# A change to a kernel

A Trainium2 kernel in raw Bass for eight cores. Each change is traced through the code before it is run; then its result is given, and at the end why.

## The inputs

From the reference program:

~~~python
D_MODEL = 2048
BATCH = 4
SEQ = 2048
DEPTH = 1
D_MIX = D_MODEL
D_RET = D_MIX // 2
D_S5 = D_MIX - D_RET
RET_HEADS = 4
RET_HEAD_DIM = D_RET // RET_HEADS
RET_CHUNK = 128
S5_GROUP = 16
S5_GROUPS = D_S5 // S5_GROUP
S5_STATE = 64
S5_DT_MIN = 0.001
S5_DT_MAX = 0.1
D_FF = -(-8 * D_MODEL // (3 * 256)) * 256
N_PROJ = 4 * D_RET + D_S5
ROPE_BASE = 10000.0
EPS = 1e-6
def setup_inputs(seed: int = 0) -> dict:
    key = jax.random.key(seed)
    ks = jax.random.split(key, 24)
    f32 = jnp.float32
    def nrm(k, shape, scale):
        return jax.random.normal(k, shape, f32) * scale
    n_idx = jnp.arange(S5_STATE, dtype=f32)
    x = nrm(ks[0], (BATCH, SEQ, D_MODEL), 1.0)
    c = nrm(ks[1], (BATCH, D_MODEL), 1.0)
    w_ada = nrm(ks[2], (DEPTH, D_MODEL, 6 * D_MODEL), D_MODEL ** -0.5)
    b_ada = nrm(ks[3], (DEPTH, 6 * D_MODEL), 0.01)
    norm1_w = 1.0 + nrm(ks[4], (DEPTH, D_MODEL), 0.02)
    w_in = nrm(ks[5], (DEPTH, D_MODEL, N_PROJ), D_MODEL ** -0.5)
    ret_norm_w = 1.0 + nrm(ks[6], (DEPTH, D_RET), 0.02)
    s5_a_re = -0.5 + nrm(ks[7], (DEPTH, S5_GROUPS, S5_STATE), 0.01)
    s5_a_im = math.pi * n_idx + nrm(ks[8], (DEPTH, S5_GROUPS, S5_STATE), 0.01)
    s5_log_step = jax.random.uniform(ks[9], (DEPTH, S5_GROUPS), f32,
                                     math.log(S5_DT_MIN), math.log(S5_DT_MAX))
    s5_b_re = nrm(ks[10], (DEPTH, S5_GROUPS, S5_STATE, S5_GROUP), (2 * S5_GROUP) ** -0.5)
    s5_b_im = nrm(ks[11], (DEPTH, S5_GROUPS, S5_STATE, S5_GROUP), (2 * S5_GROUP) ** -0.5)
    s5_c_re = nrm(ks[12], (DEPTH, S5_GROUPS, S5_GROUP, S5_STATE), 0.5)
    s5_c_im = nrm(ks[13], (DEPTH, S5_GROUPS, S5_GROUP, S5_STATE), 0.5)
    s5_d = nrm(ks[14], (DEPTH, S5_GROUPS, S5_GROUP), 1.0)
    w_glu = nrm(ks[15], (DEPTH, D_S5, D_S5), D_S5 ** -0.5)
    b_glu = nrm(ks[16], (DEPTH, D_S5), 0.01)
    w_out = nrm(ks[17], (DEPTH, D_MIX, D_MODEL), D_MIX ** -0.5)
    norm2_w = 1.0 + nrm(ks[18], (DEPTH, D_MODEL), 0.02)
    w_gate_up = nrm(ks[19], (DEPTH, D_MODEL, 2 * D_FF), D_MODEL ** -0.5)
    w_down = nrm(ks[20], (DEPTH, D_FF, D_MODEL), D_FF ** -0.5)
    final_norm_w = 1.0 + nrm(ks[21], (D_MODEL,), 0.02)
    return {'x': x, 'c': c, 'w_ada': w_ada, 'b_ada': b_ada, 'norm1_w': norm1_w,
            'w_in': w_in, 'ret_norm_w': ret_norm_w,
            's5_a_re': s5_a_re, 's5_a_im': s5_a_im, 's5_log_step': s5_log_step,
            's5_b_re': s5_b_re, 's5_b_im': s5_b_im, 's5_c_re': s5_c_re, 's5_c_im': s5_c_im,
            's5_d': s5_d, 'w_glu': w_glu, 'b_glu': b_glu, 'w_out': w_out,
            'norm2_w': norm2_w, 'w_gate_up': w_gate_up, 'w_down': w_down,
            'final_norm_w': final_norm_w}
~~~

## The kernel

This version passes the check below. Parts that the changes do not touch are left out, as marked.

~~~python
import collections
import numpy as np
import concourse.bass as bass
import concourse.mybir as mybir
from concourse.bass_utils import run_bass_kernel_spmd
F32 = mybir.dt.float32
BF16 = mybir.dt.bfloat16
AF = mybir.ActivationFunctionType
ALU = mybir.AluOpType
AX = mybir.AxisListType
D = 2048
NT = 1024
# ... lines 13 to 19 left out
RING = [("A", a) for a in range(8)] + [
    ("U", 0), ("A", 8), ("KV", 0), ("A", 9), ("KV", 1), ("A", 10), ("U", 1), ("A", 11), ("KV", 2), ("A", 12), ("KV", 3), ("A", 13),
    ("QK", 0), ("A", 14), ("VG", 0), ("A", 15), ("GLU", 0), ("A", 16), ("QK", 1), ("A", 17), ("VG", 1), ("A", 18),
    ("QK", 2), ("A", 19), ("VG", 2), ("A", 20), ("QK", 3), ("A", 21), ("VG", 3), ("A", 22), ("A", 23),
    ("WO", 0), ("WO", 1), ("WO", 2), ("WO", 3)]
SLOT = {tile: q for q, tile in enumerate(RING)}
class Names:
    pass
def declare(nc):
# ... lines 29 to 31 left out
    d.xm = din("xm", [NT, D]); d.xp = din("xp", [NP, D])
    d.pmask = din("pmask", [128, 1]); d.cT = din("cT", [128, 16])
    d.w_ada = din("w_ada", [24, 128, 8192]); d.b_ada = din("b_ada", [1, 6 * D]); d.b_adaT = din("b_adaT", [128, 96])
    d.n1w = din("n1w", [128, 16]); d.n2w = din("n2w", [128, 16]); d.fnw = din("fnw", [1, D])
# ... lines 36 to 44 left out
    d.ident = din("ident", [128, 128]); d.tri = din("tri", [128, 128])
# ... lines 46 to 50 left out
    d.out = nc.dram_tensor("out", [NT, D], F32, kind="ExternalOutput").ap()
# ... lines 52 to 55 left out
class Map:
    def __init__(self, nc, base):
        self.nc, self.at = nc, base
    def __call__(self, name, shape, dt=F32):
        n = int(np.prod(shape[1:])) * (2 if dt == BF16 else 4)
        off = self.at
        self.at = off + -(-n // 32) * 32
        assert self.at <= 229344, (name, self.at)
        return self.nc.alloc_sbuf_tensor_at(name, list(shape), dt, offset=off)
def place(nc):
    t = Names()
    m = Map(nc, 16512)
    t.identb = m("identb", [128, 128], BF16)
    t.a2 = m("a2", [128, 16]); t.sh2 = m("sh2", [128, 16])
    t.ssq = m("ssq", [128, 16]); t.rstd = m("rstd", [128, 16])
# ... lines 71 to 79 left out
    t.cT = m("cT_sb", [128, 16]); t.condb = m("condb", [128, 16], BF16)
# ... lines 81 to 83 left out
    t.crep = m("crep", [128, 16, 128], BF16)
    zone = m.at
    t.hp = m("hp", [128, 16, NP], BF16); t.hm = m("hm", [128, 16, NT], BF16)
    ring = m.at
    t.ring = [m(f"ring{i}", [128, 8192], BF16) for i in range(3)]
# ... lines 89 to 94 left out
    m = Map(nc, x)
    t.xs = [m(f"xs{i}", [128, D]) for i in range(2)]; t.xn = [m(f"xn{i}", [128, D], BF16) for i in range(2)]
    t.junk = m("junk", [128, D], BF16)
    assert m.at <= y
    m = Map(nc, y)
    t.Are, t.Aim, t.dtt, t.ar, t.ph, t.cre, t.cim, t.tA, t.tB, t.tC, t.tD = [m("s5_" + n, [128, 32]) for n in "Are Aim dtt ar ph cre cim tA tB tC tD".split()]
    t.E = m("s5_E", [128, 17, 32])
    vb = m.at
    t.eA, t.eF, t.mag, t.PWre, t.PWim = [m("s5_" + n, [128, 17, 32]) for n in "eA eF mag PWre PWim".split()]
    t.Bre, t.Bim, t.Cre, t.Cim, t.Crn, t.bbre, t.bbim, t.tE = [m("s5_" + n, [128, 32, 16]) for n in "Bre Bim Cre Cim Crn bbre bbim tE".split()]
    t.pb = [m(f"pb{i}", [128, 4, 9, 16]) for i in range(2)]
    t.Bst = [m(f"Bst{r}", [128, 4, 8, 16], BF16) for r in range(2)]
    t.CLb = [[m(f"CLb{r}{i}", [128, 4, 9, 16], BF16) for r in range(2)] for i in range(2)]
# ... lines 108 to 113 stand in the diff
    t.ssmg = m("ssmg", [128, 8, NT], BF16); t.stateb = m("stateb", [128, 4, 512], BF16)
    heads = m.at
    t.iota = m("iota_sb", [128, 256])
    t.cosp = [m(f"cosp{i}", [128, 128]) for i in range(2)]; t.sinp = [m(f"sinp{i}", [128, 128]) for i in range(2)]
    t.cosC = [m(f"cosC{i}", [128, 256]) for i in range(3)]; t.sinC = [m(f"sinC{i}", [128, 256]) for i in range(3)]
    t.frac = m("frac", [128, 256]); t.fabs = m("fabs", [128, 256]); t.prod = m("prod", [128, 256]); t.turn = m("turn", [128, 256])
    t.m1 = m("m1", [128, 2, 256]); t.m2 = m("m2", [128, 2, 256]); t.w = m("w_s5", [128, 2, 256]); t.r = m("r_s5", [128, 2, 256])
    t.m3 = m("m3", [128, 2, 128]); t.m4 = m("m4", [128, 2, 128])
    t.sp = [m(f"sprev{i}", [128, 2, 128], BF16) for i in range(2)]
# ... lines 123 to 126 left out
    m = Map(nc, y)
    t.mixT = m("mixT", [128, 8, NT], BF16)
    m = Map(nc, heads)
    t.g1bc = m("g1bc", [128, D]); t.g2bc = m("g2bc", [128, D])
# ... lines 131 to 134 left out
    m = Map(nc, x)
# ... lines 136 to 139 left out
    m = Map(nc, zone)
# ... lines 141 to 145 left out
    m = Map(nc, zone)
    t.xres = m("xres", [128, 8, D])
    place_ffn(nc, t, fixb, ring, x, y, heads)
    t.b = [nc.alloc_psum_tensor(f"bank{i}", [128, 512], F32) for i in range(8)]
    return t
def place_ffn(nc, t, fixb, ring, x, y, heads):
    wo = [ring + 16384 * (SLOT["WO", i] % 3) for i in range(3)]
    tail = Map(nc, heads + 16384)
    t.h2T = [tail(f"h2T{i}", [128, NT], BF16) for i in range(12)]
    crep = Map(nc, t.crep_at)
    t.h2T += [crep(f"h2T{i}", [128, NT], BF16) for i in range(12, 14)]
    m = Map(nc, wo[1])
# ... lines 158 to 160 left out
    m = Map(nc, wo[0])
    t.wgu += [m(f"wgu{i}", [128, 2, 16, 128], BF16) for i in range(1, 3)]
    m = Map(nc, wo[2])
    t.act = [m(f"act{i}", [128, NT], BF16) for i in range(8)]
    m = Map(nc, heads)
    t.act += [m(f"act{i}", [128, NT], BF16) for i in range(8, 12)]
    m = Map(nc, x + 16384)
    t.dw = [m(f"dw{i}", [128, 512]) for i in range(2)]
    t.xn2 = [m(f"xn2_{i}", [128, D], BF16) for i in range(2)]
    assert m.at <= y
    m = Map(nc, x + 18432)
    t.sgb = [m(f"sgb{i}", [128, 512], BF16) for i in range(2)]
    t.act += [m(f"act{i}", [128, NT], BF16) for i in range(12, 16)]
    m = Map(nc, y + 18432)
    t.act.append(m("act16", [128, NT], BF16))
    assert m.at <= heads
    m = Map(nc, fixb)
    t.act.append(m("act17", [128, NT], BF16))
    assert m.at <= t.crep_at
    wd = [Map(nc, x), Map(nc, y)]
    t.wd = [m(f"wd{i}", [128, 18, 512], BF16) for i, m in enumerate(wd)]
    wl = [Map(nc, x), Map(nc, y)]
    t.wl = [wl[i % 2](f"wl{i}", [128, 8, 512], BF16) for i in range(4)]
    m = Map(nc, heads + 16384)
    t.fnw = m("fnw_sb", [128, D]); t.ob = [m(f"ob{i}", [128, D]) for i in range(2)]
    m = Map(nc, y + 16384)
    t.junk2 = m("junk2", [128, D], BF16)
    m = Map(nc, t.crep_at)
# ... lines 189 to 195 stand in the diff
    "pe_qk rot rot_out pe_vg vg pe_sc scv sca pe_out gst gmv gsr grs yn rtok pe_rt mix "
    "pe_glu sgl ms "
    "pe_wo wm xo n2_sq n2_sr n2_rs n2_xn n2_tr n2_h n2_hv mod2 "
    "pe_gu sl act dmul pe_dn xd fsq fsr frs fob"
).split()
class Sems(collections.namedtuple("Sems", SEM_NAMES)):
    pass
def semaphores(nc):
    s = Sems(*[nc.alloc_semaphore(n) for n in SEM_NAMES])
    def slots(name, k):
        return [nc.alloc_semaphore(f"{name}{i}") for i in range(k)]
    s.d_ring = slots("d_ring", 3); s.d_xs = slots("d_xs", 3); s.d_st = slots("d_st", 2); s.d_mat = slots("d_mat", 2)
# ... lines 208 to 219 left out
def consumed(s, q):
    kind, i = RING[q]
    if kind == "A":
        return s.pe_ada, i + 1
    if kind == "U":
# ... lines 225 to 234 left out
def landed(e, s, kind, i):
    q = SLOT[kind, i]
    e.wait_ge(s.d_ring[q % 3], 16 * (q // 3 + 1))
    return q % 3
def run(kind, first, n):
    return [(kind, first + i) for i in range(n)]
PROJ = (run("U", 0, 16) + run("A", 8, 1) + run("KV", 0, 8) + run("A", 9, 1) + run("KV", 8, 8) + run("A", 10, 1)
        + run("U", 16, 16) + run("A", 11, 1) + run("KV", 16, 8) + run("A", 12, 1) + run("KV", 24, 8) + run("A", 13, 1)
        + run("QK", 0, 8) + run("A", 14, 1) + run("VG", 0, 8) + run("A", 15, 1) + run("GLU", 0, 16) + run("A", 16, 1)
        + run("QK", 8, 8) + run("A", 17, 1) + run("VG", 8, 8) + run("A", 18, 1) + run("QK", 16, 8) + run("A", 19, 1)
        + run("VG", 16, 8) + run("A", 20, 1) + run("QK", 24, 8) + run("A", 21, 1) + run("VG", 24, 8) + run("A", 22, 2)
# ... lines 246 to 248 left out
def proj_free(e, s, r):
# ... lines 250 to 252 left out
    if kind == "U":
        e.wait_ge(s.u, i + 1)
    elif kind == "KV":
        e.wait_ge(s.vp, i + 1)
        e.wait_ge(s.krot, 2 * i + 2)
    elif kind == "QK":
        e.wait_ge(s.rot, 2 * i + 2)
    elif kind == "VG":
        e.wait_ge(s.vg, 2 * i + 2)
    elif kind == "GLU":
        e.wait_ge(s.sgl, i + 1)
    elif kind == "A":
        e.wait_ge(s.ada, i + 1)
    else:
        e.wait_ge(s.wm, i + 1)
# ... lines 268 to 274 stand in the diff
            return half, r - base
    return None, None
PIECES = [(b, 128 * b, min(512, 1024 - 128 * b)) for b in range(8)] + [(b, 128 * b + 512, 512 - 128 * b) for b in range(4)]
POFF = [sum(1024 - 128 * x for x in range(b)) for b in range(8)]
def ffn_tile(i):
    part = 0
    while i >= 4 * PARTS[part] + 32:
        i -= 4 * PARTS[part] + 32
        part += 1
    return part, i
def ffn_index(part, j):
    return sum(4 * n + 32 for n in PARTS[:part]) + j
def down_tile(part, q):
    return (q // 4, q % 4) if part == 2 else (q % 8, q // 8)
def strided(x):
    return x.rearrange("(c i) f -> i c f", i=8)
def sp_program(nc, d, t, s):
    e = nc.sync
    e.dma_start(out=t.cT[:], in_=d.cT[:]).then_inc(s.d_c, 16)
    def tokens(i):
# ... lines 295 to 301 stand in the diff
    tokens(1); tokens(2)
# ... lines 303 to 311 stand in the diff
        i = cc % 2
        e.wait_ge(s.clb, 2 * cc + 2)
        for r in range(2):
            e.dma_start(out=d.cls[cc, :, r, :].rearrange("p (a b) -> p a b", a=4), in_=t.CLb[i][r][:, :, 0:8, :].rearrange("p a e c -> p a (e c)")).then_inc(s.d_st[i], 16)
# ... lines 316 to 325 stand in the diff
        if cc >= 2:
            e.wait_ge(s.pe_y, 4 * (cc - 1))
        else:
            e.wait_ge(s.tz, 2)
        e.dma_start(out=t.w1[i][:], in_=d.w1s[cc].rearrange("p (a r n) -> p a r n", a=4, r=2)).then_inc(s.d_mat[i], 16)
        e.dma_start(out=t.cl[i][:], in_=d.cls[cc].rearrange("p r (a b) -> p r a b", a=4)).then_inc(s.d_mat[i], 16)
        for k in range(8):
            e.dma_start(out=t.T[i][16 * k:16 * k + 16, :, 0:(k + 1) * 16], in_=d.ks[cc, :, :, (7 - k) * 16:128]).then_inc(s.d_mat[i], 16)
    def rotary(n):
# ... lines 335 to 356 left out
    for x, seg, sem in ((t.g1bc, 2, s.d_g1), (t.g2bc, 5, s.d_g2)):
        e.dma_start(out=x[:], in_=d.b_ada[0:1, seg * D:(seg + 1) * D].partition_broadcast(128)).then_inc(sem, 16)
# ... lines 359 to 361 left out
    for tt in (0, 1, 2, 4, 5, 6, 7, 3):
# ... lines 363 to 368 left out
        e.dma_start(out=t.xres[:, tt, :], in_=strided(d.xm)[tt]).then_inc(s.d_xres[tt], 16)
# ... lines 370 to 376 left out
def pool_program(nc, d, t, s):
    e = nc.gpsimd
    src = {"A": d.w_ada, "U": d.w_u, "KV": d.w_kv, "QK": d.w_qk, "VG": d.w_vg, "WO": d.w_out}
    def load(q):
        if q >= 3:
            sem, n = consumed(s, q - 3)
            e.wait_ge(sem, n)
        kind, i = RING[q]
        if kind == "A":
            seg, cg = ADA[i]
            w = d.w_ada[seg * 4 + cg]
# ... lines 388 to 398 stand in the diff
    e.wait_ge(s.p_dve, P_PW)
    pb = Chain(e, s.pbk)
    def c_powers(cc):
        k = slice(4 * cc, 4 * cc + 4)
        def C(x):
            return x[:, k, :].unsqueeze(2).to_broadcast([128, 4, 9, 16])
        def W(x):
            return x[:, 8:17, k].rearrange("p e k -> p k e").unsqueeze(3).to_broadcast([128, 4, 9, 16])
        x, y = t.pb
        if cc >= 2:
            e.wait_ge(s.pe_prep, 3 * (cc - 2) + 3)
            e.wait_ge(s.d_st[cc % 2], 64 * (cc // 2))
        if cc:
            e.wait_ge(s.clb, 2 * cc)
        pb(e.tensor_tensor(x[:], C(t.Cre), W(t.PWre), op=ALU.mult))
        pb(e.tensor_tensor(y[:], C(t.Cim), W(t.PWim), op=ALU.mult)); pb.sync()
        e.tensor_tensor(t.CLb[cc % 2][0][:], x[:], y[:], op=ALU.subtract).then_inc(s.clb, 1)
        e.wait_ge(s.clb, 2 * cc + 1)
# ... lines 417 to 435 stand in the diff
            e.wait_ge(s.pe_st, n - 2)
        e.tensor_tensor(t.kp[n % 3][:, 0, :], t.ra[:, 0, :], t.rb[:, 1, :], op=ALU.subtract).then_inc(s.kp, 1)
        e.tensor_tensor(t.kp[n % 3][:, 1, :], t.ra[:, 1, :], t.rb[:, 0, :], op=ALU.add).then_inc(s.kp, 1)
    def previous_states(k):
        e.wait_ge(s.m34, 2 * k + 2)
        if k >= 2:
            e.wait_ge(s.pe_y, k - 1)
        e.tensor_tensor(t.sp[k % 2][:, 0, :], t.m3[:, 0, :], t.m4[:, 1, :], op=ALU.subtract).then_inc(s.sprev, 1)
        e.tensor_tensor(t.sp[k % 2][:, 1, :], t.m3[:, 1, :], t.m4[:, 0, :], op=ALU.add).then_inc(s.sprev, 1)
# ... lines 445 to 457 left out
        half, n = s5_slot(r)
# ... lines 459 to 464 left out
        half, n = s5_slot(r)
# ... lines 466 to 475 left out
    for r in range(MAIN):
# ... lines 477 to 481 left out
        if kind == "U" and i % 16 == 15 or kind == "KV" and i % 8 == 7:
            load(q); load(q + 1)
# ... lines 484 to 510 left out
    for i in range(3):
        load(q); load(q + 1)
        q += 2
    for h in range(1, 4):
# ... lines 515 to 517 left out
        load(q); load(q + 1); load(q + 2); load(q + 3)
        q += 4
    gate(3)
    while q < len(RING):
        load(q)
# ... lines 523 to 552 left out
def pe_program(nc, d, t, s):
# ... lines 554 to 556 left out
    def ada(r, a):
        bank = r % 3 if a >= 8 else a % 2
        if a >= 8:
            proj_free(e, s, r)
        elif a >= 2:
            e.wait_ge(s.ada, a - 1)
        w = t.ring[landed(e, s, "A", a)]
        for kc in range(16):
            ins = e.matmul(t.b[bank][:], t.crep[:, kc, :], w[:, kc * 512:(kc + 1) * 512], start=(kc == 0), stop=(kc == 15))
        ins.then_inc(s.pe_ada, 1)
    def normed(i):
        e.wait_ge(s.n1_xn, i + 1)
# ... lines 569 to 575 stand in the diff
    def s5_matrices(cc):
        def free(q):
            if q >= 2:
                e.wait_ge(s.prep, q - 1)
        e.wait_ge(s.bst, 2 * cc + 2)
        q = 3 * cc
        free(q)
        for pair in range(4):
            for r in range(2):
                k = pair * 2 + r
                ins = e.transpose(bank_bf(t, 6 + q % 2)[:, k * 128:(k + 1) * 128], t.Bst[r][:, pair].rearrange("p a b -> p (a b)"), t.identb[:])
        ins.then_inc(s.pe_prep, 1)
        e.wait_ge(s.clb, 2 * cc + 2)
        e.wait_ge(s.d_Dd, 16)
        for half in range(2):
            q = 3 * cc + 1 + half
            free(q)
            rows = slice(64 * half, 64 * half + 64)
            for pair in range(4):
                g = 8 * cc + 2 * pair + half
                for r in range(2):
                    ins = e.matmul(t.b[6 + q % 2][0:16, pair * 128:(pair + 1) * 128], t.Bst[r][rows, pair, 0, :],
                                   t.CLb[cc % 2][r][rows, pair, 1:9, :].rearrange("p a b -> p (a b)"), start=(r == 0), stop=(r == 1))
                    if r == 0:
                        e.matmul(t.b[6 + q % 2][0:16, pair * 128 + 112:(pair + 1) * 128], t.identb[0:16, 0:16], t.Dd[:, g * 16:(g + 1) * 16], start=False, stop=False)
# ... lines 601 to 611 stand in the diff
        w = t.ring[landed(e, s, "U", cg)] if j == 0 and blk == 0 else t.ring[SLOT["U", cg] % 3]
        x = t.hm if blk else t.hp
        proj_free(e, s, r)
        if r < 2:
            e.wait_ge(s.ada, 7 + r)
        for kc in range(16):
            if r == 0:
                e.wait_ge(s.modp, kc + 1)
            elif r == 8:
                e.wait_ge(s.modm, kc + 1)
            ins = e.matmul(t.b[r % 3][:], x[:, kc, j::8] if blk else x[:, kc, j * 128:(j + 1) * 128], w[:, kc * 512:(kc + 1) * 512], start=(kc == 0), stop=(kc == 15))
        ins.then_inc(s.pe_u, 1)
    def kv_tile(r, n):
        h, tt = divmod(n, 8)
        w = t.ring[landed(e, s, "KV", h) if tt == 0 else SLOT["KV", h] % 3]
        proj_free(e, s, r)
        for kc in range(16):
            ins = e.matmul(t.b[r % 3][:], t.hp[:, kc, tt * 128:(tt + 1) * 128], w[:, kc * 512:(kc + 1) * 512], start=(kc == 0), stop=(kc == 15))
# ... lines 630 to 634 left out
            e.wait_ge(s.st, n // 8)
        if n == 0:
            e.wait_ge(s.prep, 24)
        for dc in range(2):
            ins = e.matmul(t.b[7][:, dc * 256:(dc + 1) * 256], t.kp[n % 3][:, dc, :], t.vp[n % 3][:], start=(n % 8 == 0 and dc == 0), stop=(n % 8 == 7), skip_group_check=True)
        ins.then_inc(s.pe_st, 1)
    def u_blocks(k):
        if k % 16 == 0:
            e.wait_ge(s.u, 16 * (k // 16 + 1))
# ... lines 644 to 650 stand in the diff
                ins = e.transpose(bank_bf(t, 4)[:, (2 * g + blk) * 128:(2 * g + blk + 1) * 128], t.utok[:, blk, l + g, :], t.identb[:])
        ins.then_inc(s.pe_trp, 1)
    def s_block(k):
        cc = k // 4
        if k % 4 == 0:
            e.wait_ge(s.d_mat[cc % 2], 160 * (cc // 2 + 1))
        e.wait_ge(s.ub, k + 1)
        if k:
            e.wait_ge(s.m12, 2 * k)
# ... lines 660 to 663 left out
    def outputs(k):
        cc = k // 4
# ... lines 666 to 668 left out
        elif k % 4 == 0:
# ... lines 670 to 677 left out
    def to_features(cc, half):
# ... lines 679 to 682 left out
        for i in range(4 * half, 4 * half + 4):
            ins = e.transpose(bank_bf(t, 4)[:, (4 + i % 4) * 128:(5 + i % 4) * 128], t.gy[:, 7 - i, :, :].rearrange("p g c -> p (g c)"), t.identb[:])
        ins.then_inc(s.pe_ft, 1)
    def s5_before(r):
        half, n = s5_slot(r)
# ... lines 688 to 692 left out
        if 0 <= n < 16:
            if n == 0 and half:
                e.wait_ge(s.ft, 8)
            elif n >= 8 and n % 4 < 2:
# ... lines 697 to 699 left out
        half, n = s5_slot(r)
# ... lines 701 to 707 left out
    for r in range(MAIN):
        kind, i = PROJ[r]
        s5_before(r)
        if kind == "U":
            u_tile(r, i)
            if i in (16, 17):
                kv_state(i - 2)
        elif kind == "KV":
            kv_tile(r, i)
            if i % 16 >= 2:
                kv_state(i - 2)
# ... lines 719 to 724 stand in the diff
        h, p = divmod(j, 8)
        w = t.ring[landed(e, s, "QK", h) if p == 0 else SLOT["QK", h] % 3]
        g, half = (p % 4) // 2, p % 2
        col = (p // 4) * 256 + half * 128
        proj_free(e, s, r)
        for kc in range(16):
            ins = e.matmul(t.b[r % 3][:], w[:, kc * 512 + col:kc * 512 + col + 128], t.hm[:, kc, g * 512:(g + 1) * 512], start=(kc == 0), stop=(kc == 15))
        ins.then_inc(s.pe_qk, 1)
    def vg_tile(r, j):
        h, tt = divmod(j, 8)
        w = t.ring[landed(e, s, "VG", h) if tt == 0 else SLOT["VG", h] % 3]
        proj_free(e, s, r)
        for kc in range(16):
            ins = e.matmul(t.b[r % 3][:], t.hm[:, kc, tt * 128:(tt + 1) * 128], w[:, kc * 512:(kc + 1) * 512], start=(kc == 0), stop=(kc == 15))
# ... lines 739 to 758 left out
    def retention(h):
        e.wait_ge(s.vg, 16 * h + 16)
        e.wait_ge(s.st, h + 1)
        for a in range(8):
# ... lines 763 to 766 left out
            elif i >= 4 and i % 2 == 0:
# ... lines 768 to 778 left out
    def ret_transpose(h, half):
# ... lines 780 to 782 left out
        for dc in range(2):
            for i in range(4):
                ins = e.transpose(bank_bf(t, 3)[:, (dc * 4 + i) * 128:(dc * 4 + i + 1) * 128], t.rtok[4 * half + i][:, dc * 128:(dc + 1) * 128], t.identb[:])
        ins.then_inc(s.pe_rt, 1)
        done.rt += 1
    def glu(r0):
        w = t.ring[landed(e, s, "GLU", 0)]
# ... lines 790 to 797 left out
    for h in range(4):
# ... lines 799 to 807 left out
        ada(r, (14, 17, 19, 21)[h])
# ... lines 809 to 816 left out
        ada(r, (15, 18, 20, 22)[h])
        r += 1
        if h == 3:
            ada(r, 23)
            r += 1
        scores(h)
        if h == 0:
            glu(r)
            r += 16
            ada(r, 16)
            r += 1
    def wo_part(w, kcs):
        p, tt, cg = w // 16, (w % 16) // 2, w % 2 + 2 * (w // 16)
        wt = t.ring[landed(e, s, "WO", cg) if tt == 0 else SLOT["WO", cg] % 3]
        for kc in kcs:
            src = t.mixT[:, kc, tt::8] if kc < 8 else t.mixS[:, kc - 8, tt * 128:(tt + 1) * 128]
            ins = e.matmul(t.b[(r + w) % 3][:], src, wt[:, kc * 512:(kc + 1) * 512], start=(kc == 8), stop=(kc == 7))
        return ins
    def norm2_transpose(tt):
        e.wait_ge(s.n2_xn, tt + 1)
        for half in range(2):
# ... lines 838 to 840 left out
            for f in range(8):
                ins = e.transpose(bank_bf(t, 4 + j % 4)[:, f * 128:(f + 1) * 128], t.xn2[tt % 2][:, (half * 8 + f) * 128:(half * 8 + f + 1) * 128], t.identb[:])
# ... lines 843 to 860 left out
    def ffn_free(i):
# ... lines 862 to 867 left out
        elif j % 2:
# ... lines 869 to 898 left out
                    e.wait_ge(s.act, (FIRST[part] + fi + 1) * 2)
                ins = e.matmul(t.b[i % 8][:], t.act[fi][:, tt * 128:(tt + 1) * 128], w[:, fi, :], start=(fi == 0), stop=(fi == n - 1))
            ins.then_inc(s.pe_dn, 1)
            i += 1
def act_program(nc, d, t, s):
    e = nc.scalar
    e.wait_ge(s.d_c, 16)
    e.activation(t.condb[:], t.cT[:], AF.Silu).then_inc(s.condb, 1)
    def square(i):
# ... lines 908 to 920 stand in the diff
            e.copy(h[:, half * 8:half * 8 + 8, c:c + 128], bank_bf(t, XB[j % 3]).rearrange("p (a b) -> p a b", a=8)).then_inc(s.n1_h, 1)
    def s5_matrices(cc):
        i = cc % 2
        if cc >= 2:
            e.wait_ge(s.d_st[i], 64 * (cc // 2))
        for k in range(3):
            q = 3 * cc + k
            e.wait_ge(s.pe_prep, q + 1)
            if k == 0:
                e.copy(t.w1o[i][:], bank_bf(t, 6 + q % 2)).then_inc(s.prep, 1)
            else:
                e.copy(t.ko[i][:, k - 1::2, :], t.b[6 + q % 2][0:16, :].rearrange("p (a b) -> p a b", a=4)).then_inc(s.prep, 1)
    square(0); square(1); square(2)
    e.wait_ge(s.d_lam, 64)
    e.activation(t.dtt[:], t.dtt[:], AF.Exp).then_inc(s.p_act, 1)
# ... lines 936 to 942 stand in the diff
    e.activation(t.mag[:], t.eA[:], AF.Exp).then_inc(s.p_act, 1)
    token_tiles(1)
    e.wait_ge(s.p_dve, P_F)
    e.activation(t.PWim[:], t.eF[:], AF.Sin, scale=TWO_PI).then_inc(s.p_act, 1)
# ... lines 947 to 956 stand in the diff
            e.wait_ge(s.m34, 2 * k - 4)
        e.wait_ge(s.fr2, k + 1)
        e.activation(t.sinC[i][:], t.frac[:], AF.Sin, scale=-TWO_PI).then_inc(s.tab, 1)
        e.activation(t.fabs[:], t.frac[:], AF.Abs).then_inc(s.tab1, 1)
        e.wait_ge(s.tab1, k + 1)
        e.activation(t.cosC[i][:], t.fabs[:], AF.Sin, scale=-TWO_PI, bias=t.halfpi[:, 0:1]).then_inc(s.tab, 1)
    def turns(k):
        if k == 0:
            e.wait_ge(s.d_iota, 16)
        else:
            e.wait_ge(s.fr2, k)
        e.activation(t.prod[:], t.iota[:], AF.Copy, scale=t.ph8[:, k:k + 1]).then_inc(s.prod, 1)
    def u_tile(r, i):
        cg, j = divmod(i, 16)
# ... lines 971 to 977 stand in the diff
        dst = t.utok[:, blk, :, 16 * (7 - j):16 * (8 - j)]
        src = t.b[r % 3][:].rearrange("p (a b) -> p a b", b=16)
        if blk:
            e.copy(dst, src).then_inc(s.u, 1)
        else:
            e.activation(dst, src, AF.Copy, scale=t.pmask[:, 0:1]).then_inc(s.u, 1)
    def prefix_value(r, n):
        h, tt = divmod(n, 8)
# ... lines 986 to 994 left out
    def u_blocks(k):
# ... lines 996 to 998 left out
        e.copy(t.ub[k % 4][:], bank_bf(t, 4)[:, 0:512].rearrange("p (a b) -> p a b", a=2)).then_inc(s.ub, 1)
# ... lines 1000 to 1005 left out
    def to_features(cc, half):
        e.wait_ge(s.pe_ft, 2 * cc + half + 1)
        e.copy(t.ssmg[:, cc, half * 512:half * 512 + 512], bank_bf(t, 4)[:, 512:1024]).then_inc(s.ft, 1)
    def s5_last(r):
        half, n = s5_slot(r)
# ... lines 1011 to 1013 left out
        if n == -1:
            turns(k + 1)
        if -1 <= n < 15:
            tables(k + 1)
        if -1 <= n < 14:
            turns(k + 2)
    def s5_first(r):
        half, n = s5_slot(r)
        if half is None:
            return
        if 0 <= n < 16:
            u_blocks(16 * half + n)
        if n >= 7 and n % 4 in (3, 0):
            to_features(4 * half + (n - 7) // 4, (n + 1) % 4)
        if n >= 6 and n % 4 == 2:
            gelu(4 * half + n // 4 - 1)
    for r in range(MAIN):
        kind, i = PROJ[r]
# ... lines 1032 to 1037 stand in the diff
            if i in (10, 26):
                state(i // 8 - 1)
            prefix_value(r, i)
        if r in LATE:
            s5_matrices(LATE[r])
        s5_last(r)
    def vg_tile(r, j):
        h, tt = divmod(j, 8)
        e.wait_ge(s.pe_vg, j + 1)
# ... lines 1047 to 1062 left out
    def mixed(h, half):
# ... lines 1064 to 1067 left out
        for dc in range(2):
            e.activation(t.mixT[:, 2 * h + dc, half * 512:half * 512 + 512], bank_bf(t, 3)[:, dc * 512:dc * 512 + 512], AF.Copy, scale=t.rnw[:, 2 * h + dc:2 * h + dc + 1]).then_inc(s.mix, 1)
# ... lines 1070 to 1099 left out
    def square2(tt):
# ... lines 1101 to 1103 left out
        e.activation(t.junk2[:], t.xres[:, tt, :], AF.Square, accum_out=t.ssq2[:, tt:tt + 1]).then_inc(s.n2_sq, 1)
        e.wait_ge(s.n2_sq, tt + 1)
        e.activation(t.rstd2[:, tt:tt + 1], t.ssq2[:, tt:tt + 1], AF.Sqrt, scale=1.0 / D, bias=t.eps[:, 0:1]).then_inc(s.n2_sr, 1)
    def normed2(tt):
# ... lines 1108 to 1110 left out
        for f in range(8):
            e.activation(t.h2T[f][:, tt * 128:(tt + 1) * 128], bank_bf(t, 4 + 2 * tt % 4)[:, f * 128:(f + 1) * 128], AF.Identity,
# ... lines 1113 to 1125 left out
    for tt in range(8):
# ... lines 1127 to 1130 left out
        e.activation(t.junkf[:], t.xres[:, tt, :], AF.Square, accum_out=q).then_inc(s.fsq, 1)
        e.wait_ge(s.fsq, tt + 1)
        e.activation(t.rstdf[:, tt:tt + 1], q, AF.Sqrt, scale=1.0 / D, bias=t.eps[:, 0:1]).then_inc(s.fsr, 1)
P_EA, P_F, P_PW = 6, 12, 14
def dve_program(nc, d, t, s):
    e = nc.vector
    p = Chain(e, s.p_dve)
    vc = Chain(e, s.vchain)
    p(e.memset(t.halfpi[:], TWO_PI / 4))
    p(e.memset(t.eps[:], EPS))
    e.wait_ge(s.condb, 1)
    e.tensor_copy(t.crep[:], t.condb[:].unsqueeze(2).to_broadcast([128, 16, 128])).then_inc(s.crep, 1)
# ... lines 1143 to 1146 left out
    def magnitudes():
        e.wait_ge(s.d_lam, 64)
        e.wait_ge(s.p_act, 1)
        v(e.tensor_tensor(t.ar[:], t.Are[:], t.dtt[:], op=ALU.mult))
        v(e.tensor_tensor(t.tA[:], t.Aim[:], t.dtt[:], op=ALU.mult))
        v(e.tensor_scalar(t.ph[:], t.tA[:], 1.0 / TWO_PI, None, op0=ALU.mult))
        v(e.tensor_tensor(t.eA[:], t.E[:], b17(t.ar), op=ALU.mult))
        assert p.n == P_EA
    def turns():
        v(e.tensor_scalar(t.tB[:], t.ph[:], 8.0, None, op0=ALU.mult))
        v(e.tensor_scalar(t.tC[:], t.tB[:], ROUND, -ROUND, op0=ALU.add, op1=ALU.add))
        v(e.tensor_tensor(t.ph8[:], t.tB[:], t.tC[:], op=ALU.subtract))
        v(e.tensor_tensor(t.eF[:], t.E[:], b17(t.ph), op=ALU.mult))
        e.wait_ge(s.p_act, 2)
        v(e.tensor_scalar(t.eA[:], t.eF[:], ROUND, -ROUND, op0=ALU.add, op1=ALU.add))
        v(e.tensor_tensor(t.eF[:], t.eF[:], t.eA[:], op=ALU.subtract))
        assert p.n == P_F
    def input_matrices():
        e.wait_ge(s.p_act, 5)
        e.wait_ge(s.d_s5, 64)
        v(e.tensor_tensor(t.PWre[:], t.PWre[:], t.mag[:], op=ALU.mult))
        v(e.tensor_tensor(t.PWim[:], t.PWim[:], t.mag[:], op=ALU.mult))
        assert p.n == P_PW
        v(e.tensor_copy(t.rho[:], t.mag[:, 8, :]))
        lre, lim = t.PWre[:, 1, :], t.PWim[:, 1, :]
        v(e.tensor_scalar(t.tA[:], lre, -1.0, None, op0=ALU.add))
        v(e.tensor_tensor(t.tB[:], t.Are[:], t.Are[:], op=ALU.mult))
        v(e.tensor_tensor(t.tC[:], t.Aim[:], t.Aim[:], op=ALU.mult))
        v(e.tensor_tensor(t.tB[:], t.tB[:], t.tC[:], op=ALU.add))
        v(e.reciprocal(t.tD[:], t.tB[:]))
        v(e.tensor_tensor(t.cre[:], t.tA[:], t.Are[:], op=ALU.mult))
        v(e.tensor_tensor(t.tC[:], lim, t.Aim[:], op=ALU.mult))
        v(e.tensor_tensor(t.cre[:], t.cre[:], t.tC[:], op=ALU.add))
        v(e.tensor_tensor(t.cre[:], t.cre[:], t.tD[:], op=ALU.mult))
        v(e.tensor_tensor(t.cim[:], lim, t.Are[:], op=ALU.mult))
        v(e.tensor_tensor(t.tC[:], t.tA[:], t.Aim[:], op=ALU.mult))
        v(e.tensor_tensor(t.cim[:], t.cim[:], t.tC[:], op=ALU.subtract))
        v(e.tensor_tensor(t.cim[:], t.cim[:], t.tD[:], op=ALU.mult))
        def bc(x):
            return x[:].unsqueeze(2).to_broadcast([128, 32, 16])
        v(e.tensor_tensor(t.bbre[:], t.Bre[:], bc(t.cre), op=ALU.mult))
        v(e.tensor_tensor(t.tE[:], t.Bim[:], bc(t.cim), op=ALU.mult))
        v(e.tensor_tensor(t.bbre[:], t.bbre[:], t.tE[:], op=ALU.subtract))
        v(e.tensor_tensor(t.bbim[:], t.Bim[:], bc(t.cre), op=ALU.mult))
        v(e.tensor_tensor(t.tE[:], t.Bre[:], bc(t.cim), op=ALU.mult))
        v(e.tensor_tensor(t.bbim[:], t.bbim[:], t.tE[:], op=ALU.add))
        e.wait_ge(s.d_small, 96)
        e.tensor_scalar(t.vdecm[:], t.vdecay[:], t.pmask[:, 0:1], None, op0=ALU.mult).then_inc(s.vdec, 1)
    def b_powers(cc):
        k = slice(4 * cc, 4 * cc + 4)
        def B(x):
            return x[:, k, :].unsqueeze(2).to_broadcast([128, 4, 8, 16])
        def W(x):
            return x[:, 0:8, k].rearrange("p e k -> p k e").unsqueeze(3).to_broadcast([128, 4, 8, 16])
        x, y = t.vb
        if cc:
            e.wait_ge(s.pe_prep, 3 * cc)
            e.wait_ge(s.bst, 2 * cc)
        for r, (pa, pb, op) in enumerate(((t.PWre, t.PWim, ALU.subtract), (t.PWim, t.PWre, ALU.add))):
            vb(e.tensor_tensor(x[:], B(t.bbre), W(pa), op=ALU.mult))
            vb(e.tensor_tensor(y[:], B(t.bbim), W(pb), op=ALU.mult)); vb.sync()
            e.tensor_tensor(t.Bst[r][:], x[:], y[:], op=op).then_inc(s.bst, 1)
            e.wait_ge(s.bst, 2 * cc + r + 1)
    vb = Chain(e, s.vbk)
    def ada(a):
        seg, cg = ADA[a]
        bank = t.b[PLACE["A", a] % 3 if a >= 8 else a % 2]
        c = slice(cg * 512, (cg + 1) * 512)
        f = slice(4 * cg, 4 * cg + 4)
        e.wait_ge(s.pe_ada, a + 1)
        if seg in (2, 5):
            g = t.g1bc if seg == 2 else t.g2bc
            e.wait_ge(s.d_g1 if seg == 2 else s.d_g2, 16)
            e.tensor_tensor(g[:, c], bank[:], g[:, c], op=ALU.add).then_inc(s.ada, 1)
            return
        vc.sync()
        if a > 8:
            e.wait_ge(s.mod2, a - 8)
        for i in range(4):
            ins = e.scalar_tensor_tensor(t.diag[:, i, :], bank[:, i * 128:(i + 1) * 128], 1.0, t.identb[:], op0=ALU.mult, op1=ALU.mult, accum_out=t.ared[:, i:i + 1])
        ins.then_inc(s.ada, 1)
        e.wait_ge(s.ada, a + 1)
        b = t.badaT[:, seg * 16 + 4 * cg:seg * 16 + 4 * cg + 4]
        if seg in (0, 3):
            out = t.sh1 if seg == 0 else t.sh2
            ins = e.tensor_tensor(out[:, f], t.ared[:], b, op=ALU.add)
        else:
            out, w = (t.a1, t.n1w) if seg == 1 else (t.a2, t.n2w)
            vc(e.scalar_tensor_tensor(t.ared2[:], t.ared[:], 1.0, b, op0=ALU.add, op1=ALU.add)); vc.sync()
            ins = e.tensor_tensor(out[:, f], t.ared2[:], w[:, f], op=ALU.mult)
        if seg in (0, 1):
            vc(ins); vc.sync()
        else:
            ins.then_inc(s.mod2, 1)
    def normed(i):
        q = t.rstd[:, i:i + 1]
        e.wait_ge(s.n1_sr, i + 1)
        e.reciprocal(q, q).then_inc(s.n1_rs, 1)
# ... lines 1245 to 1277 stand in the diff
        e.wait_ge(s.turn, k + 1)
        e.wait_ge(s.prod, k + 1)
        e.scalar_tensor_tensor(t.frac[:], t.turn[:], ROUND, t.prod[:], op0=ALU.subtract, op1=ALU.subtract).then_inc(s.fr2, 1)
    def two(x, c=slice(0, 256)):
        return x[:, c].unsqueeze(1).to_broadcast([128, 2, c.stop - c.start])
    def rotate(k):
        S = t.b[5][:].rearrange("p (a b) -> p a b", a=2)
        e.wait_ge(s.pe_S, k + 1)
        e.wait_ge(s.tab, 2 * k + 2)
# ... lines 1287 to 1314 left out
        half, n = s5_slot(r)
# ... lines 1316 to 1322 left out
        half, n = s5_slot(r)
# ... lines 1324 to 1329 left out
    for r in range(MAIN):
# ... lines 1331 to 1334 left out
        elif kind == "A":
            ada(i)
        s5_last(r)
    def qk_tile(r, j):
        h, q = divmod(j, 8)
        g, half = (q % 4) // 2, q % 2
# ... lines 1341 to 1345 left out
        elif q == 4 and h == 0:
# ... lines 1347 to 1383 left out
    for h in range(4):
# ... lines 1385 to 1391 left out
        ada((14, 17, 19, 21)[h])
        ada((15, 18, 20, 22)[h])
        if h == 3:
            ada(23)
        scores(h)
        if h == 0:
# ... lines 1398 to 1401 left out
            ada(16)
# ... lines 1403 to 1417 left out
    def normed2(tt):
        e.wait_ge(s.n2_tr, 2 * tt + 2)
        for f in range(8, 16):
            e.tensor_scalar(t.h2T[f][:, tt * 128:(tt + 1) * 128], bank_bf(t, 5 + 2 * tt % 4)[:, (f - 8) * 128:(f - 7) * 128],
# ... lines 1422 to 1488 left out
def make_in_maps(inp):
# ... lines 1490 to 1519 left out
    def beside(a, b):
        return weights(np.concatenate([a.reshape(D, 4, 1, 256), b.reshape(D, 4, 1, 256)], axis=2).reshape(D, 2048), 512)
# ... lines 1522 to 1525 left out
    common = dict(
# ... lines 1527 to 1535 left out
        ident=np.eye(128, dtype=f32), tri=np.triu(np.ones((128, 128), f32)),
# ... lines 1537 to 1541 left out
    for r in range(8):
        b, half = r // 2, r % 2
        m = dict(common)
        here = slice(half * 1024, half * 1024 + 1024)
        m["xm"] = np.ascontiguousarray(x[b, here])
# ... lines 1547 to 1561 left out
        b, half = r // 2, r % 2
        out[b, half * 1024:(half + 1) * 1024] = res.results[r]["out"]
    return out
~~~

## The check

Each version is built for the chip and then run in the instruction-level simulator with its race detector on. The run must end, and the outputs must be finite and agree with the reference within bounds. A version can fail by a data race, a semaphore race, a deadlock, NaN or inf, wrong values, a read of memory that it has not written, or a refusal by the build. The simulator fills memory that was never written with NaN and refuses most reads of bytes that still belong to an earlier tile.

## Change 1, to the kernel above

~~~diff
--- before.py
+++ after.py
@@ -108,6 +108,8 @@
     t.w1o = [m(f"w1o{i}", [128, 1024], BF16) for i in range(2)]; t.ko = [m(f"ko{i}", [16, 8, 128], BF16) for i in range(2)]
     t.Dd = m("Dd", [16, 1024], BF16)
     t.xs.append(m("xs2", [128, D]))
+    m = Map(nc, ring + 16384 * (SLOT["A", 8] % 3))
+    t.xm = [m(f"xm{i}", [128, D]) for i in range(2)] + t.xs[2:]
     m = Map(nc, vb)
     t.vb = [m(f"vb{i}", [128, 4, 8, 16]) for i in range(2)]
     m = Map(nc, y)
@@ -189,7 +191,7 @@
     t.junkf = m("junkf", [128, D], BF16)
 SEM_NAMES = (
     "d_c d_cond d_small d_identb d_lam d_s5 d_Dd d_iota d_fnw d_kq d_g1 d_g2 "
-    "condb crep pe_ada ada vchain p_dve p_act n1_sq n1_sr n1_rs n1_xn n1_tr n1_h modp modm "
+    "condb crep pe_ada ada vchain p_dve p_act n1_sq n1_sr n1_rs n1_xn n1_tr n1_h n1_hv modp modm "
     "cneg vbk bst pbk clb pe_prep prep tz "
     "pe_u u prod turn fr2 tab1 tab ub pe_trp pe_S m12 w scan m34 sprev gelu pe_y pe_ft ft "
     "pe_kv krot kp vp vdec pe_st st "
@@ -268,7 +270,16 @@
 def bank_bf(t, i):
     return t.b[i][:].bitcast(BF16)
 XB = (3, 4, 5)
-LATE = {3: 3, 5: 4, 8: 5, 10: 6, 12: 7}
+LATE = {2: 6, 5: 7}
+def token_tile(t, i):
+    return (t.xs if i < 8 else t.xm)[i % 3]
+def normed_out(e, s, j):
+    if j < 16:
+        e.wait_ge(s.n1_h, j + 1)
+    elif j % 2:
+        e.wait_ge(s.n1_hv, (j - 16) // 2 + 1)
+    else:
+        e.wait_ge(s.n1_h, 16 + (j - 16) // 2 + 1)
 def s5_slot(r):
     for half, base in ((0, PLACE["KV", 0]), (1, PLACE["KV", 16])):
         if base - 1 <= r < base + 21:
@@ -295,7 +306,7 @@
         if i >= 3:
             e.wait_ge(s.n1_xn, i - 2)
         src = d.xp if i < 8 else d.xm
-        e.dma_start(out=t.xs[i % 3][:], in_=src[(i % 8) * 128:(i % 8 + 1) * 128, :]).then_inc(s.d_xs[i % 3], 16)
+        e.dma_start(out=token_tile(t, i)[:], in_=src[(i % 8) * 128:(i % 8 + 1) * 128, :]).then_inc(s.d_xs[i % 3], 16)
     tokens(0)
     for x, y in ((t.n1w, d.n1w), (t.n2w, d.n2w), (t.badaT, d.b_adaT)):
         e.dma_start(out=x[:], in_=y[:]).then_inc(s.d_cond, 16)
@@ -303,9 +314,11 @@
     for x, y in ((t.Are, d.A_re), (t.Aim, d.A_im), (t.dtt, d.LS)):
         e.dma_start(out=x[:], in_=y[:]).then_inc(s.d_lam, 16)
     e.dma_start(out=t.E[:], in_=d.E.rearrange("p (a b) -> p a b", b=32)).then_inc(s.d_lam, 16)
-    tokens(3)
+    for i in range(3, 6):
+        tokens(i)
     for x, y in ((t.Bre, d.B_re), (t.Bim, d.B_im), (t.Cre, d.C_re), (t.Cim, d.C_im)):
         e.dma_start(out=x[:], in_=y.rearrange("p (a b) -> p a b", b=16)).then_inc(s.d_s5, 16)
+    tokens(6); tokens(7)
     for x, y in ((t.pmask, d.pmask), (t.tri, d.tri), (t.rnw, d.rnw), (t.bglu, d.bglu), (t.kscale, d.kscale), (t.vdecay, d.vdecay)):
         e.dma_start(out=x[:], in_=y[:]).then_inc(s.d_small, 16)
     def store(cc):
@@ -316,10 +329,13 @@
         e.wait_ge(s.prep, 3 * cc + 3)
         e.dma_start(out=d.w1s[cc], in_=t.w1o[i][:]).then_inc(s.d_st[i], 16)
         e.dma_start(out=d.ks[cc], in_=t.ko[i][:]).then_inc(s.d_st[i], 16)
-    for i in range(4, 16):
+    for cc in range(6):
+        store(cc)
+    landed(e, s, "U", 0)
+    e.wait_ge(s.pe_ada, 7)
+    for i in range(8, 16):
         tokens(i)
-    for cc in range(8):
-        store(cc)
+    store(6); store(7)
     def mats(cc):
         i = cc % 2
         e.wait_ge(s.d_st[i], 64 * (cc // 2 + 1))
@@ -388,11 +404,17 @@
         else:
             w = d.w_glu if kind == "GLU" else src[kind][i]
         e.dma_start(out=t.ring[q % 3][:], in_=w).then_inc(s.d_ring[q % 3], 16)
+    def tokens_landed(i):
+        e.wait_ge(s.d_xs[i % 3], 16 * (i // 3 + 1))
+    e.dma_start(out=t.identb[:], in_=d.ident[:]).then_inc(s.d_identb, 16)
     load(0)
-    e.dma_start(out=t.identb[:], in_=d.ident[:]).then_inc(s.d_identb, 16)
-    load(1); load(2)
+    tokens_landed(2)
+    load(1)
+    tokens_landed(5)
+    load(2)
     e.dma_start(out=t.Dd[:], in_=d.Ddiag[:]).then_inc(s.d_Dd, 16)
-    load(3); load(4)
+    tokens_landed(7)
+    load(3)
     e.wait_ge(s.d_s5, 64)
     e.tensor_scalar(t.Crn[:], t.Cre[:], -1.0, None, op0=ALU.mult).then_inc(s.cneg, 1)
     e.wait_ge(s.cneg, 1)
@@ -417,19 +439,19 @@
         pb(e.tensor_tensor(x[:], C(t.Crn), W(t.PWim), op=ALU.mult))
         pb(e.tensor_tensor(y[:], C(t.Cim), W(t.PWre), op=ALU.mult)); pb.sync()
         e.tensor_tensor(t.CLb[cc % 2][1][:], x[:], y[:], op=ALU.subtract).then_inc(s.clb, 1)
-    for cc in range(2):
-        load(5 + cc)
+    for cc in range(5):
         c_powers(cc)
-    load(7); load(8); load(9)
-    c_powers(2)
+        load(4 + cc)
+    c_powers(5); c_powers(6)
+    c_powers(7)
+    tokens_landed(13)
     load(10)
     e.wait_ge(s.n1_xn, 16)
+    load(9)
     e.wait_ge(s.n1_sq, 16)
     e.wait_ge(s.n1_tr, 32)
     for i in range(2):
         e.memset(t.T[i][:], 0.0).then_inc(s.tz, 1)
-    for cc in range(3, 8):
-        c_powers(cc)
     def prefix_key(n):
         e.wait_ge(s.krot, 2 * n + 2)
         if n >= 3:
@@ -569,7 +591,7 @@
         for half in range(2):
             j = 2 * i + half
             if j >= 3:
-                e.wait_ge(s.n1_h, j - 2)
+                normed_out(e, s, j - 3)
             for f in range(8):
                 ins = e.transpose(bank_bf(t, XB[j % 3])[:, f * 128:(f + 1) * 128], t.xn[i % 2][:, (half * 8 + f) * 128:(half * 8 + f + 1) * 128], t.identb[:])
             ins.then_inc(s.n1_tr, 1)
@@ -601,11 +623,14 @@
             ins.then_inc(s.pe_prep, 1)
     e.wait_ge(s.crep, 1)
     e.wait_ge(s.d_identb, 16)
-    for a in range(8):
+    for a, tiles, blocks in ((0, (0,), ()), (1, (1, 2, 3), ()), (2, (4, 5), ()), (3, (6, 7), ()), (4, (), ()),
+                             (5, (), (0,)), (6, (), (1, 2)), (7, (), (3, 4))):
+        for i in tiles:
+            normed(i)
+        for cc in blocks:
+            s5_matrices(cc)
         ada(None, a)
-        normed(2 * a); normed(2 * a + 1)
-        if a >= 5:
-            s5_matrices(a - 5)
+    s5_matrices(5)
     def u_tile(r, i):
         cg, j = divmod(i, 16)
         blk, j = divmod(j, 8)
@@ -644,7 +669,7 @@
         if k:
             e.wait_ge(s.ub, k)
         if k == 0:
-            e.wait_ge(s.n1_h, 32)
+            normed_out(e, s, 30); normed_out(e, s, 31)
         l = 2 * (k % 16)
         for g in range(2):
             for blk in range(2):
@@ -719,6 +744,8 @@
         else:
             ada(r, i)
         s5_after(r)
+        if r < 8:
+            normed(8 + r)
         if r in LATE:
             s5_matrices(LATE[r])
     def qk_tile(r, j):
@@ -908,13 +935,13 @@
         e.wait_ge(s.d_xs[i % 3], 16 * (i // 3 + 1))
         if i:
             e.wait_ge(s.n1_sq, i)
-        e.activation(t.junk[:], t.xs[i % 3][:], AF.Square, accum_out=t.ssq[:, i:i + 1]).then_inc(s.n1_sq, 1)
+        e.activation(t.junk[:], token_tile(t, i)[:], AF.Square, accum_out=t.ssq[:, i:i + 1]).then_inc(s.n1_sq, 1)
         e.wait_ge(s.n1_sq, i + 1)
         if i == 0:
             e.wait_ge(s.p_dve, 2)
         e.activation(t.rstd[:, i:i + 1], t.ssq[:, i:i + 1], AF.Sqrt, scale=1.0 / D, bias=t.eps[:, 0:1]).then_inc(s.n1_sr, 1)
     def normed(i):
-        for half in range(2):
+        for half in range(2 if i < 8 else 1):
             j = 2 * i + half
             h, c = (t.hp, i * 128) if i < 8 else (t.hm, (i - 8) * 128)
             e.wait_ge(s.n1_tr, j + 1)
@@ -936,7 +963,7 @@
     def token_tiles(a):
         for i in (2 * a, 2 * a + 1):
             normed(i)
-            if i + 3 < 16:
+            if i + 3 < 8:
                 square(i + 3)
     token_tiles(0)
     e.wait_ge(s.p_dve, P_EA)
@@ -947,10 +974,10 @@
     e.activation(t.eA[:], t.eF[:], AF.Abs).then_inc(s.p_act, 1)
     e.wait_ge(s.p_act, 4)
     e.activation(t.PWre[:], t.eA[:], AF.Sin, scale=-TWO_PI, bias=t.halfpi[:, 0:1]).then_inc(s.p_act, 1)
-    for a in range(2, 8):
-        token_tiles(a)
-        if a >= 5:
-            s5_matrices(a - 5)
+    token_tiles(2); token_tiles(3)
+    for cc in range(6):
+        s5_matrices(cc)
+    square(8)
     def tables(k):
         i = k % 3
         if k >= 3:
@@ -971,7 +998,6 @@
         blk, j = divmod(j, 8)
         e.wait_ge(s.pe_u, i + 1)
         if i == 0:
-            e.wait_ge(s.n1_tr, 32)
             e.wait_ge(s.d_small, 96)
         if i == 16:
             e.wait_ge(s.pe_trp, 16)
@@ -1032,6 +1058,10 @@
         s5_first(r)
         if kind == "U":
             u_tile(r, i)
+            if r < 8:
+                if r < 7:
+                    square(9 + r)
+                normed(8 + r)
             if i == 17:
                 state(1)
         elif kind == "KV":
@@ -1245,33 +1275,53 @@
         e.wait_ge(s.n1_rs, i + 1)
         if i >= 2:
             e.wait_ge(s.n1_tr, 2 * i - 2)
-        e.tensor_scalar(t.xn[i % 2][:], t.xs[i % 3][:], q, None, op0=ALU.mult).then_inc(s.n1_xn, 1)
+        e.tensor_scalar(t.xn[i % 2][:], token_tile(t, i)[:], q, None, op0=ALU.mult).then_inc(s.n1_xn, 1)
     def modulate(h, fc, sem):
         e.tensor_scalar(h[:, fc, :], h[:, fc, :], t.a1[:, fc:fc + 1], t.sh1[:, fc:fc + 1], op0=ALU.mult, op1=ALU.add).then_inc(sem, 1)
     e.wait_ge(s.d_identb, 16)
-    for a in range(8):
-        normed(2 * a); normed(2 * a + 1)
-        if a == 0:
-            e.wait_ge(s.d_cond, 48)
-        ada(a)
-        if a == 0:
-            magnitudes()
-        elif a == 1:
-            turns()
-        elif a == 2:
-            input_matrices()
-        elif a in (4, 5, 7):
-            if a == 4:
-                e.wait_ge(s.n1_h, 16)
-            for fc in {4: range(8), 5: range(8, 12), 7: range(12, 16)}[a]:
-                modulate(t.hp, fc, s.modp)
-        if a in (3, 5, 6):
-            b_powers((3, 5, 6).index(a))
-    e.wait_ge(s.n1_h, 32)
+    def second_half(i):
+        c = (i - 8) * 128
+        e.wait_ge(s.n1_tr, 2 * i + 2)
+        e.tensor_copy(t.hm[:, 8:16, c:c + 128], bank_bf(t, XB[(2 * i + 1) % 3]).rearrange("p (a b) -> p a b", a=8)).then_inc(s.n1_hv, 1)
+    normed(0)
+    e.wait_ge(s.d_cond, 48)
+    ada(0)
+    normed(1); normed(2)
+    magnitudes()
+    normed(3)
+    ada(1)
+    turns()
+    normed(4); normed(5)
+    ada(2)
+    input_matrices()
+    normed(6); normed(7)
+    b_powers(0)
+    ada(3)
+    e.wait_ge(s.n1_h, 16)
+    for fc in range(8):
+        modulate(t.hp, fc, s.modp)
+    b_powers(1)
+    ada(4)
+    b_powers(2)
+    ada(5)
+    for fc in range(8, 12):
+        modulate(t.hp, fc, s.modp)
+    b_powers(3)
+    ada(6)
+    b_powers(4); b_powers(5)
+    ada(7)
+    for fc in range(12, 16):
+        modulate(t.hp, fc, s.modp)
+    for i in range(8, 16):
+        normed(i)
+        if i > 8:
+            second_half(i - 1)
+        if i in (8, 11):
+            b_powers(6 if i == 8 else 7)
+    second_half(15)
+    normed_out(e, s, 30); normed_out(e, s, 31)
     for fc in range(16):
         modulate(t.hm, fc, s.modm)
-    for cc in range(3, 8):
-        b_powers(cc)
     def phases(k):
         if k:
             e.wait_ge(s.tab, 2 * k)
~~~

### Trace

**Step 1. Hunks in order.**
- `place`: `t.xm`, two [128, 2048] fp32 tiles laid over a ring slot, plus `xs2`.
- `SEM_NAMES`: `n1_hv` added.
- `LATE` becomes {2: 6, 5: 7}; `token_tile` and `normed_out` are new.
- SP: `tokens` uses `token_tile`; tiles 3 to 7 move earlier, stores 0 to 5 precede tiles 8 to 15, with waits on U0 and `pe_ada` 7.
- Pool: loads are paced by `d_xs`; `c_powers` interleaves with loads 4 to 8; load 10 goes before load 9.
- PE: prefix tiles and `s5_matrices(0..5)` spread over the eight `ada`s; main tiles follow u tiles 0 to 7; `u_blocks(0)` waits through `normed_out`.
- ACT: main tiles copy only half 0; squares move into the main loop; `n1_tr` 32 is dropped at `i == 0`.
- DVE: reordered; `second_half` copies half 1 of `hm`.

**Step 2. Bytes of `t.xm`.** In `RING`, A0 to A7 are q 0 to 7, U0 is 8, A8 is 9, so the slot is 9 % 3 = 0. A slot is 8192 × 2 = 16384 bytes, and two tiles of 8192 fill it exactly. Slot 0 holds q 0, 3, 6, 9. Is A6 done before tile 9 lands in `xm0`? SP does `e.wait_ge(s.pe_ada, 7)` first, and PE increments that after its last read of A6. Does A8 come too early? `load(9)` follows `e.wait_ge(s.n1_xn, 16)`; each `n1_xn` follows the DVE read and, through `n1_sr`, the ACT square. Closed on both ends.

Reuse inside: tile 12 in `xm0` waits `n1_xn` 10, which is the read of tile 9. Tile 8 uses `xs2` after `n1_xn` 6, the read of tile 5.

**Step 3. `n1_h` and `n1_hv` counts.** ACT gives 16 for the prefix and 8 for the main tiles, 24 in all; DVE gives 8. `normed_out` at j = 15 asks `n1_h` 16, at j = 16 asks 17, at j = 17 asks `n1_hv` 1, at 30 asks 24, at 31 asks 8. All agree. PE at j = 19 (bank 4) waits for j = 16, also bank 4; at j = 20 (bank 5) for j = 17, which DVE read from `XB[2]` = 5. ACT on bank 4 and DVE on bank 5 are different banks, so the collision rule of the Trainium skill's PSUM page is not met. DVE reading bf16 PSUM into SBUF is legal there too.

**Step 4. Start-up cycle?** DVE `normed(0)`, `ada(0)`, `normed(1)`, `normed(2)`, then `magnitudes` (needs `p_act` 1, given after square 2). p_dve is 2 + 4 = 6 = `P_EA`. ACT `token_tiles(0)` needs only transposes 0 to 3. DVE `normed(3)` needs square 3, in `token_tiles(0)`, and `n1_tr` 4. PE `normed(3)`, j = 7, needs `n1_h` 5, ACT tile 2 after `mag`, after `magnitudes`. Then PE `ada(1)`, DVE `ada(1)`, `turns`. ACT reaches `P_F` after squares 5 and 6; tile 6 needs `n1_xn` 4, already given. `input_matrices` needs `d_s5` and `d_small`; SP issues `d_small` after tile 7, which needs `n1_xn` 5, from `normed(4)` before it. Pool's load 2 needs tile 5 (`n1_xn` 3), and load 3 needs tile 7 (`n1_xn` 5); neither needs A2 or A3. No cycle.

**Step 5. S5 chain.** `b_powers(1)` needs `pe_prep` 3: PE does `s5_matrices(0)` after `ada(4)`, which needs `ada` 3, given by DVE `ada(2)`, and load 4 after `c_powers(0)`. Its `free` needs `prep`, from ACT after `token_tiles(3)`, whose inputs precede `b_powers(0)`. Middle: `b_powers(2)` needs `pe_prep` 6, block 1 after PE `ada(5)`; that needs `ada` 4 (DVE `ada(3)`) and load 5. `c_powers(2)` needs `pe_prep` 3 and `d_st[0]` 64, from `store(0)`; load 6 follows. `b_powers(4)` needs `pe_prep` 12, block 3, placed after PE `ada(6)`, whose result DVE took just before. `b_powers(5)` needs 15, block 4, still before PE `ada(7)`. Block 5 needs `bst` 12 and `clb` 12; `c_powers(5)` follows load 8, which needs only `pe_ada` 6. `c_powers(7)` needs `pe_prep` 18 and `store(5)`, which SP issues before it waits for U0. Runs through.

**Step 6. Main tiles in the loop.** r = 0: PE u tile 0 needs `modp` 16, given before DVE `normed(8)`. ACT has done square 8, copies u 0, squares tile 9, then waits `n1_tr` 17; PE `normed(8)` needs `n1_xn` 9. DVE `normed(9)` then needs square 9. r = 2: block 6 needs `bst` 14, from `b_powers(6)` right after `normed(8)`, and `clb` 14. DVE's `b_powers(7)` comes after `second_half(10)` (`n1_tr` 22, PE r = 2) and needs `pe_prep` 21, PE also at r = 2. r = 5: block 7 needs `bst` 16 and `clb` 16, both earlier. Last, r = 7: no square, ACT copies tile 15, DVE does `second_half(15)`. Tile 13 needs `n1_xn` 11, so Pool's `tokens_landed(13)` opens before load 10 is needed at r = 17. A8 is read at r = 16 behind `d_ring[0]` 64.

**Step 7. `hm` and modulation.** ACT writes chunks 0 to 7 and DVE 8 to 15, disjoint. `modulate(t.hm…)` follows both `normed_out` waits, and u tile 8 waits on `modm`. For `hp`, chunks 0 to 7 are now modulated after `ada(3)` instead of `ada(4)`. `ADA` is left out. The old chunks 8 to 11 after `ada(5)` require A0 to A5 to be the shift and scale of column groups 0 to 2; a pairwise order makes the new place right, but the line is unseen.

**Step 8. The dropped `n1_tr` 32.** What did it guard? u tile 0 writes `t.utok`, whose place is left out. Its size from `t.utok[:, blk, l + g, :]` is 2 × 32 × 128 × 2 = 16384 bytes, exactly `xs0` plus `xs1`. If it lies there, tiles 6 and 7 were the last users: u 0 follows `modp` 16, after DVE `normed(7)`, and main tiles avoid `xs0` and `xs1`. An overlap with `xn` would race, but moving tiles 8 to 15 into the ring only makes sense for the former. `T` still waits for `n1_xn` 16, `n1_sq` 16 and `n1_tr` 32.

**Step 9. Later users of the region at `y`.** `xs2` is last used by tile 14 (r = 6), and the last S5 block is at r = 5. `turns(0)` comes at r = 16, after `modm` gated r = 8. `mats` follows `store(7)`, which needs `prep` 24. `u_blocks(0)` takes bank 4 after `normed_out` 30 and 31. u tiles 0 and 1 wait `ada` 7 and 8 for banks 0 and 1.

**Step 10. Weighing.** No printed line yields a fault. The riskiest new access is the token DMA into ring slot 0, closed by `pe_ada` 7 before and `n1_xn` 16 after. What remains is the hidden place of `utok`, where a race would be the likeliest failure, and the hidden `ADA` order. The forecast is a pass.

Verdict before the run: it passes the check (chance of passing: 85 in 100).

### Result

The version passed the check. It also gave the right result on a Trainium2 chip.

## Why change 1 passed

A near version failed with a data race:

~~~text
RaceCondition: Single-core race (core 0)
READ(hm_75) without proper synchronization with prior op WRITE(hm_75) which is DVE instruction #183, but this READ is only synchronized with DVE instructions through #182.
Prior Instruction I-13345 : DVE TensorCopy out=[dt.bfloat16@hm_75_set+8960:[[16384, 128], [1024, 8], [1, 128]]] in=[dt.bfloat16@bank5_set:[[1024, 128], [1, 1024]]]  update:S[n1_hv]++1
[cut]
~~~

From that version to this one:

~~~diff
--- before.py
+++ after.py
@@ -1320,5 +1320,5 @@
             b_powers(6 if i == 8 else 7)
     second_half(15)
-    normed_out(e, s, 30)
+    normed_out(e, s, 30); normed_out(e, s, 31)
     for fc in range(16):
         modulate(t.hm, fc, s.modm)
~~~

The delicate point is the join before `modulate(t.hm, fc, s.modm)`. ACT copies chunks 0 to 7 of `hm` and counts `n1_h`; DVE's `second_half` copies chunks 8 to 15 and counts `n1_hv`. The in-place modulation on DVE reads both. `normed_out(e, s, 30); normed_out(e, s, 31)` asks for `n1_h` 24 and `n1_hv` 8, so all sixteen half-copies are covered.

The near version kept only the first wait. `n1_h` 24 reaches back through ACT and PE to `n1_xn` 16, but of `n1_hv` only to 6: PE's j = 30 waited for `normed_out` of 27. Tiles 14 and 15 of the second half stay unordered. The message fits. Its write starts at element 8960 = 8 × 1024 + 768, chunk 8 and tile 14, from bank 5, `XB[29 % 3]`. "Only through #182" is likely `normed(15)`'s `tensor_scalar`, issued just before.

The reader is cut; likely it is `modulate` at fc = 8. The rule is a skill page's: on the Vector engine, program order does not make a same-engine read after write safe.

The trace in hindsight. Step 7 decided it ("follows both `normed_out` waits"), with the counts of step 3, 24 and 8, which recount correctly. Step 10 ranked another access, the token DMA into ring slot 0, as riskiest; that one holds too.

False: step 1, "tiles 3 to 7 move earlier". `tokens(3)` already stood there; only tiles 4 to 7 move. Step 8's "moving tiles 8 to 15 into the ring" is false too: by `token_tile`, tiles 8, 11 and 14 go to `xs2`, and only 9, 10, 12, 13 and 15 lie in the ring slot.

Step 7 rested on the unseen `ADA`, and step 8 on a guess at the place of `utok`. The pass settles that the new modulation order gives right values and that dropping `n1_tr` 32 raced with nothing in the simulator; the chip run gave the right result.

To carry over. When a copy into one buffer is split between two engines with two counters, check that the joining reader waits for the last count of each, including the counter its own Vector engine raises.
